# A change to a kernel

A Trainium2 kernel in raw Bass for eight cores. Each change is traced through the code before it is run; then its result is given, and at the end why.

## The inputs

From the reference program:

~~~python
D_MODEL = 2048
BATCH = 2
SEQ = 8192
DEPTH = 1
CHUNK = 64
D_MIX = D_MODEL
CONV_WIDTH = D_MIX // 2
CONV_HEADS = 8
CONV_HEAD_DIM = CONV_WIDTH // CONV_HEADS
CONV_K = 3
POOL_WIDTH = D_MIX - CONV_WIDTH
POOL_WINDOWS = (2, 4, 8, 16)
N_POOL_GROUPS = len(POOL_WINDOWS)
POOL_GROUP_DIM = POOL_WIDTH // N_POOL_GROUPS
IN_PROJ_WIDTH = 3 * CONV_WIDTH + POOL_WIDTH
D_FF = ((8 * D_MODEL // 3 + 255) // 256) * 256
EPS = 1e-6
kernel_name = "hybrid_shortconv_multiscale_pool_block"
def setup_inputs(seed: int = 0) -> dict:
    key = jax.random.key(seed)
    ks = jax.random.split(key, 16)
    L = DEPTH
    def nrm(k, shape, fan_in):
        return jax.random.normal(k, shape, jnp.float32) * (fan_in ** -0.5)
    def gain(k, shape):
        return 1.0 + 0.05 * jax.random.normal(k, shape, jnp.float32)
    return {
        "x": jax.random.normal(ks[0], (BATCH, SEQ, D_MODEL), jnp.float32),
        "ln_mix_pre": gain(ks[1], (L, D_MODEL)),
        "w_in": nrm(ks[2], (L, D_MODEL, IN_PROJ_WIDTH), D_MODEL),
        "conv_w": nrm(ks[3], (L, CONV_K, CONV_WIDTH), CONV_K),
        "pool_w": nrm(ks[4], (L, N_POOL_GROUPS, POOL_GROUP_DIM, POOL_GROUP_DIM), POOL_GROUP_DIM),
        "pool_scale": gain(ks[5], (L, POOL_WIDTH)),
        "w_out": nrm(ks[6], (L, D_MIX, D_MODEL), D_MIX),
        "ln_mix_post": gain(ks[7], (L, D_MODEL)),
        "ln_ffn_pre": gain(ks[8], (L, D_MODEL)),
        "w_gate": nrm(ks[9], (L, D_MODEL, D_FF), D_MODEL),
        "w_up": nrm(ks[10], (L, D_MODEL, D_FF), D_MODEL),
        "w_down": nrm(ks[11], (L, D_FF, D_MODEL), D_FF),
        "ln_ffn_post": gain(ks[12], (L, D_MODEL)),
    }
~~~

## The kernel

This version passes the check below. Parts that the changes do not touch are left out, as marked.

~~~python
import numpy as np
import concourse.bass as bass
import concourse.mybir as mybir
from concourse.bass_utils import run_bass_kernel_spmd
from contextlib import ExitStack
F32 = mybir.dt.float32
BF16 = mybir.dt.bfloat16
AF = mybir.ActivationFunctionType
ALU = mybir.AluOpType
N_CORES = 8
D = 2048
KC = 16
TT = 512
NTILE = 4
TOK = 2048
HALO = 16
DFF = 5632
FC = 44
EPS = 1e-6
NCONST = 160
C_G0, C_G1, C_G2, C_G3, C_CONV, C_PSC, C_INV = 0, 16, 32, 48, 64, 88, 96
STD_P = 3
class Count:
    def __init__(self, sem):
        self.sem, self.n, self.value = sem, 0, {}
    def tick(self, *events):
        self.n += 1
        for ev in events:
            self.value[ev] = self.n
        return 1
    def landed(self, *events):
        self.n += 16
        for ev in events:
            self.value[ev] = self.n
        return 16
    def at(self, *event):
        return self.value[event] if PASS["real"] else 1
    def has(self, *event):
        return event in self.value
PASS = {"real": False}
class Nothing:
    def then_inc(self, sem, n):
        return self
class Queue:
    def __init__(self, engine):
        self.engine, self.past = engine, {}
    def wait_ge(self, sem, value):
        if self.engine is None or self.past.get(sem.name, 0) >= value:
            return
        self.past[sem.name] = value
        self.engine.wait_ge(sem, value)
    def matmul(self, out, **kw):
        return self.engine.matmul(out, **kw) if self.engine is not None else Nothing()
    def activation(self, **kw):
        return self.engine.activation(**kw) if self.engine is not None else Nothing()
    def tensor_tensor(self, **kw):
        return self.engine.tensor_tensor(**kw) if self.engine is not None else Nothing()
    def tensor_scalar(self, **kw):
        return self.engine.tensor_scalar(**kw) if self.engine is not None else Nothing()
    def scalar_tensor_tensor(self, **kw):
        return self.engine.scalar_tensor_tensor(**kw) if self.engine is not None else Nothing()
    def memset(self, ap, value):
        return self.engine.memset(ap, value) if self.engine is not None else Nothing()
    def dma_start(self, **kw):
        return self.engine.dma_start(**kw) if self.engine is not None else Nothing()
class Ring:
    def __init__(self, slots):
        self.slots, self.turn, self.of, self.before, self.holder = list(slots), 0, {}, {}, {}
        self.kept = set()
    def take(self, *key, lo=0, keep=False):
        for _ in range(len(self.slots) + 1):
            if self.turn < lo:
                self.turn = lo
            s = self.slots[self.turn]
            self.turn = (self.turn + 1) % len(self.slots)
            if s not in self.kept:
                break
        else:
            raise RuntimeError("no buffer is free")
        if keep:
            self.kept.add(s)
        self.of[key], self.before[key] = s, self.holder.get(s)
        self.holder[s] = key
        return s
    def give(self, *key):
        self.kept.discard(self.of[key])
    def restart(self):
        self.turn, self.holder, self.kept = 0, {}, set()
def std_plan():
    plan, ns, nx, ng = {}, 0, 0, 0
    for m in range(1, 8 * STD_P + 1):
        st, x1, xg, closed = [], [], [], False
        if m >= 2:
            while ns < KC and 8.6 + 1.45 * ns < 1.73 * m:
                st.append(ns)
                ns += 1
                closed = ns == KC
            while nx < min(KC, ns + 4):
                x1.append(nx)
                nx += 1
            if ns == KC:
                for _ in range(3):
                    if ng < KC:
                        xg.append(ng)
                        ng += 1
        plan[m] = (st, closed, x1, xg)
    assert ns == KC
    return plan, list(range(ng, KC))
STD_PLAN, STD_REST = std_plan()
N_ACC = 3
J0 = 2
SEQ = [(par, j) for par in (0, 1) for j in range(J0)] + [(par, j) for j in range(J0, 8) for par in (0, 1)]
TAIL_PAIRS = [6, 7, 5, 0, 1, 2, 3, 4]
STEP = {pj: s for s, pj in enumerate(SEQ)}
POOLED = [s for s in range(16) if SEQ[s][1] % 2 == 1]
YP_AT = {s: s + 2 if SEQ[s][1] >= J0 or SEQ[s][0] == 1 else s + 1 for s in POOLED}
YP = {n: [s for s in POOLED if YP_AT[s] == n] for n in range(18)}
PST = {n: [s for s in POOLED if YP_AT[s] + 1 == n] for n in range(18)}
GROUPS = [(kind, f) for f in range(STD_P, 22) for kind in ("g", "u")]
NG = len(GROUPS)
NEXT_AT = {n + 14 * t + 1: (t, 2 * n) for t in range(2) for n in range(8)}
CONV_OUT_AT = [3, 4, 5, 7, 8, 9, 11, 12]
N_CONV_GU = 24
STD_F = [list(range(STD_P)), list(range(STD_P - 1, -1, -1))]
HALVES = [[(f, e2) for f in STD_F[par] for e2 in range(2)] for par in range(2)]
def std_unit(p, par, f, z):
    return ("std", p, par if f == 0 else 0, f, z)
# ... lines 128 to 141 left out
    slot, before, before_sums, before_isums, turn, holder = {}, {}, [], [], [0, 1, 2, 3, 4], {}
    for st in stages:
# ... lines 144 to 152 left out
        if st[0] in ("std", "gu"):
# ... lines 154 to 159 left out
STAGES, SLOT, BEFORE, BEFORE_SUMS, BEFORE_ISUMS = unit_stages()
PLACE = {st: n for n, st in enumerate(STAGES)}
def build_program():
    nc = bass.Bass("TRN2", target_bir_lowering=False)
    xt = nc.dram_tensor("xt", [NTILE, 128, KC, TT], F32, kind="ExternalInput").ap()
    xhalo_d = nc.dram_tensor("xhalo_d", [128, KC, HALO], F32, kind="ExternalInput").ap()
    consts_d = nc.dram_tensor("consts", [128, NCONST], F32, kind="ExternalInput").ap()
    w_in_d = nc.dram_tensor("wst_in", [16, 128, 4096], F32, kind="ExternalInput").ap()
    pool_w_d = nc.dram_tensor("pool_w", [4, 256, 256], F32, kind="ExternalInput").ap()
    w_out_d = nc.dram_tensor("wst_out", [8, 128, 4096], F32, kind="ExternalInput").ap()
    w_gu_d = nc.dram_tensor("wst_gu", [44, 128, 4096], F32, kind="ExternalInput").ap()
    w_dn_d = nc.dram_tensor("wst_dn", [8, 128, 11264], F32, kind="ExternalInput").ap()
    yT = nc.dram_tensor("yT", [NTILE, 128, KC, TT], F32, kind="ExternalOutput").ap()
    wo_bf = nc.dram_tensor("wo_bf", [8, 128, 4096], BF16, kind="Internal").ap()
    wd_bf = nc.dram_tensor("wd_bf", [8, 128, 11264], BF16, kind="Internal").ap()
    rsd = nc.dram_tensor("rsd", [2, 128, TT], F32, kind="Internal").ap()
    pool_w_v = pool_w_d.rearrange("g (kc p) j -> p g kc j", p=128)
    with ExitStack() as es:
        def sb(name, shape, dt):
            return es.enter_context(nc.sbuf_tensor(name, shape, dt))
        def count(name):
            return Count(es.enter_context(nc.semaphore(name)))
        XG = sb("XG", [128, 56, TT], BF16)
        F0 = sb("F0", [128, FC, TT], BF16)
        F1 = sb("F1", [128, FC, TT], BF16)
        units = [sb(f"unit{i}", [128, 4096], BF16) for i in range(5)]
        Tt = [sb(f"tt{i}", [128, TT], F32) for i in range(10)]
# ... lines 187 to 194 left out
        banks = [es.enter_context(nc.psum_tensor(f"bank{i}", [128, TT], F32)) for i in range(8)]
        mm, ac, dv = count("mm_done"), count("act_done"), count("vec_done")
        unit_in = [count(f"unit_in{i}") for i in range(5)]
        x_in = [[count(f"x{w}_in{i}") for i in range(8)] for w in range(2)]
# ... lines 199 to 213 left out
        def ps(*key):
            return banks[bank_ring.of[key]]
        def sqv(*key):
            i = sq_ring.of.get(key, 0)
            return Tt[7 + i // 2][:].bitcast(BF16)[:, (i % 2) * TT:(i % 2 + 1) * TT]
        def sc(*key):
            return Tt[sc_ring.of.get(key, 4)]
        def gt(*key):
            return Tt[gt_ring.of.get(key, 0)]
        def cst(c):
            return consts[:, c:c + 1]
        def f32v(ap):
            return ap.bitcast(F32).rearrange("p a b -> p (a b)")
        def xg(par, k):
            return XG[:, 16 * par + k, :]
        def mixed(par, k):
            if par == 0:
                return XG[:, 32 + k, :]
            return XG[:, 48 + k, :] if k < 8 else F0[:, k - 8, :]
        def ffv(par, i):
            if par:
                lo = 2 * i if i < 4 else 2 * i + 4
                return f32v(F0[:, lo:lo + 2, :])
            if i < 12:
                return f32v(XG[:, 32 + 2 * i:34 + 2 * i, :])
            return f32v(XG[:, 2 * i:2 * i + 2, :])
        def ffv2(par, n):
            if par == 0:
                t, lo = XG, 32 + 4 * n if n < 6 else 4 * n
            else:
                t, lo = F0, 4 * n if n < 2 else 4 * n + 4
            return t[:, lo:lo + 4, :].bitcast(F32).rearrange("p (k a) b -> p k (a b)", a=2)
        def xs(k, where=0):
            return f32v(F0[:, 12 + 2 * k:14 + 2 * k, :]) if where == 0 else f32v(XG[:, 16 + 2 * k:18 + 2 * k, :])
        def xs2(n, where=0):
            t = F0[:, 12 + 4 * n:16 + 4 * n, :] if where == 0 else XG[:, 16 + 4 * n:20 + 4 * n, :]
            return t.bitcast(F32).rearrange("p (k a) b -> p k (a b)", a=2)
        def x1v(i):
            return f32v(XG[:, 2 * i:2 * i + 2, :])
        def x1v2(n):
            return XG[:, 4 * n:4 * n + 4, :].bitcast(F32).rearrange("p (k a) b -> p k (a b)", a=2)
        def nxb(i):
            return f32v((F0, F1)[i // 2][:, 40 + 2 * (i % 2):42 + 2 * (i % 2), :])
        def mov(i):
            return f32v(F1[:, 2 * i:2 * i + 2, :])
        def wide(i):
            return f32v(F1[:, 32 + 3 * i:35 + 3 * i, :])[:, 0:528]
        def vbuf(par, j):
            return f32v(F0[:, 24:27, :])[:, 0:528] if par == 1 and j >= J0 else wide(1)
        def PL(i):
            return F1[:, 12 + i, :]
        poolw = F0[:, 8:12, :].rearrange("p a b -> p (a b)").rearrange("p (g k n) -> p g k n", g=4, k=2)
        def ffa(par, f):
            return (F0, F1)[par][:, f, :]
        def unit(st):
            return units[SLOT[st]]
        def unit_at(st):
            return unit_in[SLOT[st]]
        def quad(st, n):
            return unit(st)[:, 1024 * n:1024 * n + 1024]
        def SQ(z, n):
            return units[4][:, (2 * z + n) * 1024:(2 * z + n + 1) * 1024]
        def XB(lo):
            return XG[:, lo:lo + 8, :]
        IT1, IT2, IT3 = F0[:, 36:44, :], F1[:, 20:28, :], F0[:, 28:36, :]
        def IT4(lo, hi):
            if hi <= 4:
                return F1[:, 28 + lo:28 + hi, :]
            t = Tt[lo // 2 - 2][:].bitcast(BF16).rearrange("p (k n) -> p k n", n=TT)
            return t[:, lo % 2:lo % 2 + hi - lo, :]
        def csq(i):
            t = Tt[(3, 6)[(i // 2) % 2]][:].bitcast(BF16)
            return t[:, (i % 2) * TT:(i % 2 + 1) * TT]
        def tensor_program(q):
            def bank(*key, keep=False):
                b = bank_ring.take(*key, keep=keep)
                old = bank_ring.before[key]
                if old is not None and ac.has("bank", *old):
                    q.wait_ge(ac.sem, ac.at("bank", *old))
                if old is not None and dv.has("bank", *old):
                    q.wait_ge(dv.sem, dv.at("bank", *old))
                return banks[b]
            def unit_ready(st):
                q.wait_ge(unit_at(st).sem, unit_at(st).at(*st))
            def ones_mm(out, rhs, first, end):
                return q.matmul(out, lhsT=ones[:], rhs=rhs, start=first, stop=end)
            def first_norm(t):
                b = bank("x_stat", t, keep=True)
                for kc in range(KC):
                    src = ac if kc % 2 == 0 else dv
                    q.wait_ge(src.sem, src.at("x_sq", t, kc))
                    ones_mm(b[:], sqv("x_sq", t, kc), kc == 0, kc == KC - 1).then_inc(
                        mm.sem, mm.tick(("x_stat", t, kc), ("sq", "x_sq", t, kc)))
                bank_ring.give("x_stat", t)
            def in_stage(p):
                def cols(s):
                    j = SEQ[s][1]
                    u0, u1 = ("in", p, j, 0), ("in", p, j, 1)
                    return (("C", u0, 0), ("u", u0, 1), ("v", u1, 0), ("B", u1, 1))
                def wv(st, k, col):
                    o = (2 * col + k // 8) * 1024 + (k % 8) * 128
                    return unit(st)[:, o:o + 128]
                def halos(s, keep=False):
                    b = bank("halo", s, keep=keep)
                    q.wait_ge(dv.sem, dv.at("xgh"))
                    for hi, (name, st, col) in enumerate(cols(s)[:3]):
                        unit_ready(st)
                        for k in range(KC):
                            i = q.matmul(b[:, 16 * hi:16 * hi + HALO], lhsT=wv(st, k, col), rhs=xgh[:, k, :],
                                         start=k == 0, stop=k == KC - 1)
                    i.then_inc(mm.sem, mm.tick(("halo", s)))
                def M(s, part):
                    par, j = SEQ[s]
                    if p == 0 and s == 0:
                        if part == 1:
                            return
                        bs = {c[0]: bank("in", p, s, c[0]) for c in cols(s)}
                        for two in (cols(s)[:2], cols(s)[2:]):
                            unit_ready(two[0][1])
                            for k in range(KC):
                                q.wait_ge(dv.sem, dv.at("xg", p, par, k))
                                for name, st, col in two:
                                    i = q.matmul(bs[name][:], lhsT=wv(st, k, col), rhs=xg(par, k), start=k == 0, stop=k == KC - 1)
                                    if k == KC - 1:
                                        i.then_inc(mm.sem, mm.tick(("in", p, s, name)))
                    else:
                        for name, st, col in cols(s)[2 * part:2 * part + 2]:
                            b = bank("in", p, s, name)
                            unit_ready(st)
                            for k in range(KC):
                                q.wait_ge(dv.sem, dv.at("xg", p, par, k))
                                i = q.matmul(b[:], lhsT=wv(st, k, col), rhs=xg(par, k), start=k == 0, stop=k == KC - 1)
                            done = [("in", p, s, name)]
                            if par == 1 and name == "B":
                                done += [("unit", "in", p, j, 0), ("unit", "in", p, j, 1)]
                            i.then_inc(mm.sem, mm.tick(*done))
                    if p == 0 and par == 0 and part == 0:
                        halos(s)
                def stats(s):
                    for x in PST[s]:
                        pool_stats(p, x)
                    if s >= 1:
                        head_stats(p, s - 1)
                    for x in YP[s]:
                        pool_mm(p, x)
                def plain(s, col):
                    par, j = SEQ[s]
                    name, st, c = cols(s)[col]
                    b = bank("in", p, s, name)
                    unit_ready(st)
                    for k in range(KC):
                        i = q.matmul(b[:], lhsT=wv(st, k, c), rhs=xg(par, k), start=k == 0, stop=k == KC - 1)
                    done = [("in", p, s, name)]
                    if par == 1 and name == "B":
                        done.append(("unit", "in", p, j, 1))
                        if j == 7:
                            done.append(("in_done", p, 1))
                    i.then_inc(mm.sem, mm.tick(*done))
# ... lines 372 to 396 left out
                    q.wait_ge(dv.sem, dv.at("ic22", p, j))
                    product(a, quad(st, 3), lambda k: IT4(k, k + 1)[:, 0, :], False, ("in", p, s, "u"), ("unit", "in", p, j, 0))
                    bank_ring.give("ia", p, j)
                    plain(s, 3)
                    if p == 0:
                        bank_ring.give("halo", s)
                for s in range(16):
                    if SEQ[s][1] >= J0:
                        if SEQ[s][0] == 0:
                            seven(s)
                        else:
                            plain(s, 2)
                            stats(s)
                            plain(s, 3)
                        continue
                    M(s, 0)
                    stats(s)
                    if p == 0 and s == 1:
                        first_norm(1)
                    if p == 1 and s == 0:
                        acc_stats("rs3", 0, 1)
                    M(s, 1)
            def head_stats(p, s):
                par, j = SEQ[s]
                b = bank("hst", p, s)
                q.wait_ge(ac.sem, ac.at("y_sq", p, s))
                ones_mm(b[:], sqv("y_sq", p, s), True, True).then_inc(mm.sem, mm.tick(("hst", p, s), ("sq", "y_sq", p, s)))
            def pool_mm(p, s):
                par, j = SEQ[s]
                g = j // 2
                for e2 in range(2):
                    b = bank("yp", p, s, e2)
                    q.wait_ge(dv.sem, dv.at("pl", p, par, j))
                    q.wait_ge(poolw_in.sem, poolw_in.at("poolw", p))
                    for k in range(2):
                        i = q.matmul(b[:], lhsT=poolw[:, g, k, e2 * 128:(e2 + 1) * 128], rhs=PL(4 * par + (2 * g + k) % 4),
                                     start=k == 0, stop=k == 1)
                    i.then_inc(mm.sem, mm.tick(("yp", p, s, e2)))
            def pool_stats(p, s):
                b = bank("pst", p, s)
                for e2 in range(2):
                    q.wait_ge(ac.sem, ac.at("yp_sq", p, s, e2))
                    ones_mm(b[:], sqv("yp_sq", p, s, e2), e2 == 0, e2 == 1).then_inc(
                        mm.sem, mm.tick(("pst", p, s, e2), ("sq", "yp_sq", p, s, e2)))
            def acc_stats(what, p, par):
                b = bank(what, p, par)
                q.wait_ge(dv.sem, dv.at("acc_out", what, p, par))
                ones_mm(b[:], sqv("acc_out", what, p, par), True, True).then_inc(
                    mm.sem, mm.tick((what, p, par), ("sq", "acc_out", what, p, par)))
            def chain_stat(p, par, i):
                b = bank("cst", p, par, keep=True) if i == 0 else ps("cst", p, par)
                q.wait_ge(ac.sem, ac.at("x1_sq", p, par, i))
                ones_mm(b[:], csq(i), i == 0, i == KC - 1).then_inc(mm.sem, mm.tick(("cst", p, par, i)))
                if i == KC - 1:
                    bank_ring.give("cst", p, par)
            def out_tile(p, par):
                def block(i, lo, hi):
                    st = ("out", p, par, i // 2)
                    b = bank("out", p, par, i, keep=hi < KC) if lo == 0 else ps("out", p, par, i)
                    unit_ready(st)
                    w = unit(st)[:, :].rearrange("p (k n) -> p k n", n=256)
                    for k in range(lo, hi):
                        q.wait_ge(dv.sem, dv.at("mixed", p, par, k))
                        inst = q.matmul(b[:], lhsT=w[:, k, (i % 2) * 128:(i % 2 + 1) * 128], rhs=mixed(par, k),
                                        start=k == 0, stop=k == KC - 1)
                    if hi == KC:
                        bank_ring.give("out", p, par, i)
                        inst.then_inc(mm.sem, mm.tick(("out", p, par, i), ("unit", *st)))
# ... lines 465 to 485 left out
            def std_tile(p, par):
                m = 0
                for f in STD_F[par]:
                    for e2 in range(2):
                        for z in range(2):
# ... lines 491 to 493 left out
                            for h in range(2):
# ... lines 495 to 500 left out
                                if par == 0:
# ... lines 502 to 504 left out
                                    for x in STD_PLAN[m][0]:
                                        chain_stat(p, 1, x)
            def product(b, lhs, rhs, first, *done):
                for k in range(8):
                    i = q.matmul(b[:], lhsT=lhs[:, k * 128:(k + 1) * 128], rhs=rhs(k),
                                 start=first and k == 0, stop=k == 7, skip_group_check=not first)
                i.then_inc(mm.sem, mm.tick(*done))
            def xgk(lo):
                return lambda k: XG[:, lo + k, :]
            def gu_fast(p):
                for n in range(NG + 1):
# ... lines 516 to 542 left out
                    if p == 0 and n - 3 in NEXT_AT and NEXT_AT[n - 3][1] == KC - 2:
                        t = NEXT_AT[n - 3][0]
                        b = bank("nx_stat", t)
                        q.wait_ge(dv.sem, dv.at("nx_acc", t))
                        ones_mm(b[:], sqv("nx_acc", t), True, True).then_inc(mm.sem, mm.tick(("nx_stat", t), ("sq", "nx_acc", t)))
            def dn_tile(p, par):
                for c in range(8):
# ... lines 550 to 583 left out
        def scalar_program(q):
            def act(func, out, in_, *done, scale=1.0, bias=0.0):
                if func == AF.Copy:
                    return q.activation(out=out, in_=in_, func=func).then_inc(ac.sem, ac.tick(*done))
                return q.activation(out=out, in_=in_, func=func, scale=scale, bias=bias).then_inc(ac.sem, ac.tick(*done))
            def rsqrt(bank_key, n, out, *done):
                cols = out.shape[1]
                act(AF.Ln, out, ps(*bank_key)[:, 0:cols], ("bank", *bank_key), scale=1.0 / n, bias=EPS)
                q.wait_ge(ac.sem, ac.n)
                act(AF.Exp, out, out, *done, scale=-0.5)
            def sq_take(*key, lo=0):
                sq_ring.take(*key, lo=lo)
                old = sq_ring.before[key]
                if old is not None:
                    src = mm if mm.has("sq", *old) else dv
                    q.wait_ge(src.sem, src.at("sq", *old))
                return sqv(*key)
            def sc_take(*key):
                sc_ring.take(*key)
                old = sc_ring.before[key]
                if old is not None:
                    q.wait_ge(dv.sem, dv.at("sc", *old))
                return sc(*key)
            def gt_take(*key):
                gt_ring.take(*key)
                old = gt_ring.before[key]
                if old is not None:
                    q.wait_ge(dv.sem, dv.at("gt", *old))
                return gt(*key)
            def first_norm(t):
                for kc in range(KC):
                    if kc % 2 == 0:
                        out = sq_take("x_sq", t, kc)
                        q.wait_ge(x_in[0][kc // 2].sem, x_in[0][kc // 2].at("x", t, kc // 2))
                        act(AF.Square, out, xs(kc), ("x_sq", t, kc))
                    else:
                        sq_ring.take("x_sq", t, kc)
                q.wait_ge(mm.sem, mm.at("x_stat", t, KC - 1))
                rsqrt(("x_stat", t), D, Tt[t][:], ("x_rs", t))
            def heads(p, s):
                out = sc_take("head", p, s)
                q.wait_ge(mm.sem, mm.at("hst", p, s))
                rsqrt(("hst", p, s), 128, out[:], ("head", p, s))
            def pool_evac(p, s):
                for e2 in range(2):
                    q.wait_ge(mm.sem, mm.at("yp", p, s, e2))
                    if s > POOLED[0]:
                        q.wait_ge(dv.sem, dv.at("pool", p, POOLED[POOLED.index(s) - 1], e2))
                    act(AF.Copy, mov(4 + e2), ps("yp", p, s, e2)[:], ("yp", p, s, e2))
                    out = sq_take("yp_sq", p, s, e2)
                    act(AF.Square, out, ps("yp", p, s, e2)[:], ("yp_sq", p, s, e2), ("bank", "yp", p, s, e2))
            def pools(p, s):
                out = sc_take("pool", p, s)
                q.wait_ge(mm.sem, mm.at("pst", p, s, 1))
                rsqrt(("pst", p, s), 256, out[:], ("pool_rs", p, s))
            def in_stage(p):
                def folds(s):
                    par, j = SEQ[s]
                    if j >= J0 and par == 0:
                        q.wait_ge(mm.sem, mm.at("iP1", p, j))
                        q.wait_ge(dv.sem, dv.at("cu", p, s - 1))
                        act(AF.Copy, mov(0), ps("ia", p, j)[:], ("is1", p, j))
                        q.wait_ge(mm.sem, mm.at("iP5", p, j))
                        act(AF.Copy, Tt[9][:], ps("ib", p, j)[:], ("is5", p, j))
                        q.wait_ge(mm.sem, mm.at("iP6", p, j))
                        act(AF.Copy, Tt[6][:], ps("ia", p, j)[:], ("ih2", p, j))
# ... lines 650 to 673 left out
                def E1(s):
# ... lines 675 to 679 left out
                    elif s >= 1:
                        q.wait_ge(dv.sem, dv.at("pl", p, *SEQ[3 if s > 3 else s - 1]))
                    if p == 1 and s == 2 * J0 + 1:
                        q.wait_ge(y_out[5].sem, y_out[5].at("y", 0, 1, 5))
# ... lines 684 to 698 left out
                def y_square(s):
                    out = sq_take("y_sq", p, s)
                    q.wait_ge(dv.sem, dv.at("y", p, s))
                    act(AF.Square, out, mov(2 + s % 2), ("y_sq", p, s))
                if p == 1:
                    q.wait_ge(dv.sem, dv.at("xg", 1, 1, KC - 1))
                for s in range(16):
                    if p == 0 and s == 1:
# ... lines 707 to 721 left out
            def acc_rsqrt(what, p, par, out):
                q.wait_ge(mm.sem, mm.at(what, p, par))
                rsqrt((what, p, par), D, out[:], (what, p, par))
            def evac(what, p, par, i, out):
                key = (what, p, par, i)
                q.wait_ge(mm.sem, mm.at(*key))
                if i == 0:
                    act(AF.Square, Tt[2][:], ps(*key)[:], ("e_sq", *key))
                else:
                    sq = sq_take("e_sq", *key)
                    act(AF.Square, sq, ps(*key)[:], ("e_sq", *key))
                act(AF.Copy, out, ps(*key)[:], ("e", *key), ("bank", *key))
                if i == KC - 1:
                    sq_ring.take("acc_out", {"out": "rs1", "dn": "rs3"}[what], p, par)
# ... lines 736 to 750 left out
            def chain_sq(p, par, i):
                if i >= 4:
                    q.wait_ge(mm.sem, mm.at("cst", p, par, i - 4))
                q.wait_ge(dv.sem, dv.at("x1", p, par, i))
                act(AF.Square, csq(i), xs(i, par), ("x1_sq", p, par, i))
            def chain_rsqrt(p, par):
                q.wait_ge(mm.sem, mm.at("cst", p, par, KC - 1))
                rsqrt(("cst", p, par), D, Tt[1][:], ("rs2", p, par))
# ... lines 759 to 778 left out
                def silu(n):
                    f, e2 = HALVES[par][n]
                    if n >= 2:
                        f0, e0 = HALVES[par][n - 2]
                        q.wait_ge(dv.sem, dv.at("ff", p, par, 2 * f0 + e0))
                    elif par == 1:
                        q.wait_ge(dv.sem, dv.at("ff", p, 0, 4 + n))
                    q.wait_ge(mm.sem, mm.at("std", p, par, f, e2, 0))
                    act(AF.Silu, Tt[(4, 9)[n % 2]][:], ps("std", p, par, f, e2, 0)[:], ("silu", p, par, n),
                        ("bank", "std", p, par, f, e2, 0))
# ... lines 789 to 804 left out
                def fin(n, bank_key, idx):
                    if GROUPS[n][0] == "g":
                        act(AF.Silu, gt_take("gsilu", p, n, idx)[:], ps(*bank_key)[:], ("gsilu", p, n, idx), ("bank", *bank_key))
# ... lines 808 to 846 left out
            def evac_dn(p, par, i):
                if i == 0:
                    if par == 0:
                        q.wait_ge(dv.sem, dv.at("ff", p, 0, FC - 1))
                        q.wait_ge(rs_io[1].sem, rs_io[1].at("rs_out", 1))
                    else:
                        q.wait_ge(dv.sem, dv.at("acc_out", "rs3", p, 0))
                evac("dn", p, par, i, ffv(par, i))
            def dn_tile(p, par):
                for c in range(8):
                    if par == 1 and c == 0:
                        acc_rsqrt("rs3", p, 0, Tt[3])
                    if c >= 1:
                        evac_dn(p, par, 2 * c - 2)
                        evac_dn(p, par, 2 * c - 1)
                evac_dn(p, par, 14)
                evac_dn(p, par, 15)
# ... lines 864 to 878 left out
            acc_rsqrt("rs3", 1, 1, Tt[3])
        def vector_program(q):
            def tt(out, in0, in1, op, *done):
                return q.tensor_tensor(out=out, in0=in0, in1=in1, op=op).then_inc(dv.sem, dv.tick(*done))
            def stt(out, in0, scalar, in1, op1, *done):
                return q.scalar_tensor_tensor(out=out, in0=in0, scalar=scalar, in1=in1, op0=ALU.mult, op1=op1).then_inc(
                    dv.sem, dv.tick(*done))
            def own():
                q.wait_ge(dv.sem, dv.n)
            def first_norm(t):
                for kc in range(1, KC, 2):
                    old = sq_ring.before.get(("x_sq", t, kc))
                    if old is not None:
                        src = mm if mm.has("sq", *old) else ac
                        q.wait_ge(src.sem, src.at("sq", *old))
                    q.wait_ge(x_in[0][kc // 2].sem, x_in[0][kc // 2].at("x", t, kc // 2))
                    tt(sqv("x_sq", t, kc), xs(kc), xs(kc), ALU.mult, ("x_sq", t, kc))
                q.wait_ge(ac.sem, ac.at("x_rs", t))
                for kc in range(KC):
                    stt(xg(t, kc), xs(kc), cst(C_G0 + kc), Tt[t][:], ALU.mult, ("xg", 0, t, kc))
            def heads(p, s):
                par, j = SEQ[s]
                q.wait_ge(ac.sem, ac.at("head", p, s))
                q.wait_ge(dv.sem, dv.at("y", p, s))
                tt(mixed(par, j), mov(2 + s % 2), sc("head", p, s)[:], ALU.mult, ("mixed", p, par, j), ("sc", "head", p, s))
            def pools(p, s):
                par, j = SEQ[s]
                q.wait_ge(ac.sem, ac.at("pool_rs", p, s))
                for e2 in range(2):
                    c = j - 1 + e2
                    if p == 1 and par == 1 and c < 8:
                        q.wait_ge(y_out[c // 4].sem, y_out[c // 4].at("y", 0, 1, c // 4))
                    stt(mixed(par, 8 + c), mov(4 + e2), cst(C_PSC + c), sc("pool", p, s)[:], ALU.mult,
                        ("mixed", p, par, 8 + c), ("pool", p, s, e2), ("sc", "pool", p, s))
            def window_sums(p, s):
# ... lines 914 to 942 left out
            def in_stage(p):
                cu, pp = wide(0), mov(1)
                def E0(s):
# ... lines 946 to 958 left out
                    if s >= 1 and 2 * p + SEQ[s - 1][0] < NTILE - 1:
                        q.wait_ge(ac.sem, ac.at("carry_cu", 2 * p + SEQ[s - 1][0], SEQ[s - 1][1]))
                    if s >= 1:
                        q.wait_ge(dv.sem, dv.at("pp", p, s - 1))
# ... lines 963 to 967 left out
                    own()
                    q.tensor_scalar(out=pp, in0=cu[:, 2:2 + TT], scalar1=cst(C_CONV + 16 + j), scalar2=None, op0=ALU.mult).then_inc(
                        dv.sem, dv.tick(("pp0", p, s)))
                    if t > 0:
# ... lines 972 to 976 left out
                def gate(s):
                    q.wait_ge(mm.sem, mm.at("in", p, s, "B"))
                    if s >= 2:
                        q.wait_ge(ac.sem, ac.at("y_sq", p, s - 2))
                    q.wait_ge(dv.sem, dv.at("pp", p, s))
                    if s >= 2:
                        q.wait_ge(dv.sem, dv.at("mixed", p, *SEQ[s - 2]))
                    tt(mov(2 + s % 2), pp, ps("in", p, s, "B")[:], ALU.mult, ("y", p, s), ("bank", "in", p, s, "B"))
                    if SEQ[s][1] < J0:
                        window_sums(p, s)
                def sums_a(j):
                    st, z = ("in", p, j, 0), j % 2
                    q.wait_ge(unit_at(st).sem, unit_at(st).at(*st))
                    if j >= J0 + 2:
                        q.wait_ge(mm.sem, mm.at("iP6", p, j - 2))
                    tt(SQ(z, 0), quad(st, 2), quad(st, 3), ALU.add, ("iS1", p, j))
                    own()
                    tt(SQ(z, 1), SQ(z, 0), quad(st, 0), ALU.subtract, ("iS2", p, j))
# ... lines 995 to 1019 left out
                        q.wait_ge(dv.sem, dv.at("xg", p, 1, KC - 1))
# ... lines 1021 to 1073 left out
            def chain_scale(p, par, i):
                stt(mov(i), mov(i), cst(C_G1 + i), Tt[0][:], ALU.mult, ("ms", p, par, i))
            def chain_start(p, par):
                q.wait_ge(ac.sem, ac.at("rs1", p, par))
                q.wait_ge(ac.sem, ac.at("e", "out", p, par, 0))
                chain_scale(p, par, 0)
            def chain_x1(p, par, i):
                if i + 1 < KC:
                    q.wait_ge(ac.sem, ac.at("e", "out", p, par, i + 1))
                    chain_scale(p, par, i + 1)
                q.wait_ge(x_in[par][i // 2].sem, x_in[par][i // 2].at("x", 2 * p + par, i // 2, "r"))
                q.wait_ge(dv.sem, dv.at("ms", p, par, i))
                tt(xs(i, par), mov(i), xs(i, par), ALU.add, ("x1", p, par, i))
            def chain_xf(p, par, i):
                q.wait_ge(ac.sem, ac.at("rs2", p, par))
                if par == 1:
                    q.wait_ge(x1_out[1][i // 4].sem, x1_out[1][i // 4].at("x1", p, 1, i // 4))
                q.wait_ge(dv.sem, dv.at("x1", p, par, i))
                if par == 1 and i >= 1:
                    q.wait_ge(dv.sem, dv.at("xf", p, 1, i // 2))
                stt(xg(par, i), xs(i, par), cst(C_G2 + i), Tt[1][:], ALU.mult, ("xf", p, par, i))
# ... lines 1095 to 1114 left out
                def gated(n):
                    f, e2 = HALVES[par][n]
                    q.wait_ge(mm.sem, mm.at("std", p, par, f, e2, 1))
                    q.wait_ge(ac.sem, ac.at("silu", p, par, n))
                    tt(ffa(par, 2 * f + e2), ps("std", p, par, f, e2, 1)[:], Tt[(4, 9)[n % 2]][:], ALU.mult,
                       ("ff", p, par, 2 * f + e2), ("std_end", p, par), ("bank", "std", p, par, f, e2, 1))
# ... lines 1121 to 1147 left out
                def sums_a(n):
                    st, z = ("gu", p, n), n % 2
                    q.wait_ge(unit_at(st).sem, unit_at(st).at(*st))
                    if n >= 2:
                        q.wait_ge(mm.sem, mm.at("P6", p, n - 2))
                    tt(SQ(z, 0), quad(st, 2), quad(st, 3), ALU.add, ("S1", p, n))
                    own()
                    tt(SQ(z, 1), SQ(z, 0), quad(st, 0), ALU.subtract, ("S2", p, n))
                    tt(quad(st, 2), quad(st, 0), quad(st, 2), ALU.subtract, ("S3", p, n))
                def sums_b(n):
                    st = ("gu", p, n)
                    q.wait_ge(mm.sem, mm.at("P1", p, n))
                    q.wait_ge(dv.sem, dv.at("S3", p, n))
                    tt(quad(st, 0), quad(st, 1), SQ(n % 2, 1), ALU.subtract, ("S4", p, n))
                def fin(n, bank_key, idx, par, f):
                    if GROUPS[n][0] == "u":
                        q.wait_ge(ac.sem, ac.at("gsilu", p, n - 1, idx))
                        tt(ffa(par, f), ps(*bank_key)[:], gt("gsilu", p, n - 1, idx)[:], ALU.mult, ("ff", p, par, f),
                           ("bank", *bank_key), ("gt", "gsilu", p, n - 1, idx))
# ... lines 1167 to 1215 left out
            def tail_start(p, par):
                q.wait_ge(ac.sem, ac.at("rs3", p, par))
            def tail_scale(p, par, i):
                q.wait_ge(ac.sem, ac.at("e", "dn", p, par, i))
                stt(ffv(par, i), ffv(par, i), cst(C_G3 + i), Tt[3][:], ALU.mult, ("fs", p, par, i))
            def tail_add(i):
                q.wait_ge(dv.sem, dv.at("fs", 1, 1, i))
                q.wait_ge(x1_back[i // 2].sem, x1_back[i // 2].at("x1", i // 2))
                tt(x1v(i), ffv(1, i), x1v(i), ALU.add, ("y", i))
            def next_x(t, n, i):
                q.wait_ge(chunk_in[i].sem, chunk_in[i].at("op", t, n))
                q.wait_ge(rs_io[t].sem, rs_io[t].at("rs_in", t))
                stt(xg(t, n), Tt[i][:], cst(C_G0 + n), Tt[t][:], ALU.mult, ("xg", 1, t, n))
# ... lines 1229 to 1269 left out
        def gpsimd_program(q):
            state = {"load": 0, "conv": 0}
            def load(st):
# ... lines 1273 to 1283 left out
                    src = w_in_d[2 * st[2] + st[3]]
                elif st[0] == "out":
                    src = wo_bf[st[3]]
                    q.wait_ge(CONV_OF("wo", st[3]).sem, CONV_OF("wo", st[3]).at("wo", st[3]))
                elif st[0] == "std":
                    src = w_gu_d[2 * st[3] + st[4]]
                elif st[0] == "gu":
                    src = w_gu_d[2 * STD_P + st[2]]
                else:
                    size = 4096 if st[4] < 2 else 3072
                    src = wd_bf[st[3]][:, st[4] * 4096:st[4] * 4096 + size]
                    for i in range(4):
                        q.wait_ge(CONV_OF("wd", st[3], i).sem, CONV_OF("wd", st[3], i).at("wd", st[3], i))
                if PLACE[st] == 0:
                    q.wait_ge(x_in[0][4].sem, x_in[0][4].at("x", 0, 4))
                elif PLACE[st] < 4:
                    q.wait_ge(x_in[0][6].sem, x_in[0][6].at("x", 0, 6))
                b = 2048 if size == 4096 else 1024
                q.dma_start(out=unit(st)[:, 0:size].rearrange("p (a b) -> p a b", b=b),
                            in_=src.rearrange("p (a b) -> p a b", b=b)).then_inc(unit_in[s].sem, unit_in[s].landed(st))
            def done(*used):
                for st in used:
                    gone.add(st)
                while state["load"] < len(STAGES):
                    st = STAGES[state["load"]]
                    if BEFORE[st] is not None and BEFORE[st] not in gone:
                        return
                    load(st)
                    state["load"] += 1
            def convert(dst, src, *key):
                c = conv[state["conv"] % 4]
                conv_at[key] = state["conv"] % 4
                state["conv"] += 1
                if c.n:
                    q.wait_ge(c.sem, c.n)
                q.dma_start(out=dst, in_=src).then_inc(c.sem, c.landed(key))
            def CONV_OF(*key):
                return conv[conv_at.get(key, 0)]
            def load_pw(p):
                if p == 1:
                    q.wait_ge(mm.sem, mm.at("dn", 0, 0, KC - 1))
                q.dma_start(out=poolw, in_=pool_w_v).then_inc(poolw_in.sem, poolw_in.landed(("poolw", p)))
            def conv_out(u):
                convert(wo_bf[u].rearrange("p (a b) -> p a b", b=2048), w_out_d[u].rearrange("p (a b) -> p a b", b=2048), "wo", u)
            def conv_dn(u):
                c, i = divmod(u, 4)
                convert(wd_bf[c][:, i * 2816:(i + 1) * 2816].rearrange("p (a b) -> p a b", b=1408),
                        w_dn_d[c][:, i * 2816:(i + 1) * 2816].rearrange("p (a b) -> p a b", b=1408), "wd", c, i)
            def add_y(p, par, n):
                q.wait_ge(x1_out[par][n].sem, x1_out[par][n].at("x1", p, par, n))
                q.wait_ge(dv.sem, dv.at("fs", p, par, 2 * n + 1))
                q.dma_start(out=yT[2 * p + par][:, 2 * n:2 * n + 2, :], in_=ffv2(par, n), accum_op=ALU.add).then_inc(
                    y_out[n].sem, y_out[n].landed(("y", p, par, n)))
# ... lines 1337 to 1379 left out
        def sync_program(q):
            def load_x(t, n, where, *ev):
                c = x_in[where][n]
                q.dma_start(out=xs2(n, where), in_=xt[t][:, 2 * n:2 * n + 2, :]).then_inc(c.sem, c.landed(ev))
            def store_x1(p, par, n):
                q.wait_ge(dv.sem, dv.at("x1", p, par, 2 * n + 1))
                c = x1_out[par][n]
                q.dma_start(out=yT[2 * p + par][:, 2 * n:2 * n + 2, :], in_=xs2(n, par)).then_inc(c.sem, c.landed(("x1", p, par, n)))
            def reload_x1(n):
                q.wait_ge(x1_out[1][n].sem, x1_out[1][n].at("x1", 1, 1, n))
                c = x1_back[n]
                q.dma_start(out=x1v2(n), in_=yT[3][:, 2 * n:2 * n + 2, :]).then_inc(c.sem, c.landed(("x1", n)))
            def store_y(n):
                q.wait_ge(dv.sem, dv.at("y", 2 * n + 1))
                q.dma_start(out=yT[3][:, 2 * n:2 * n + 2, :], in_=x1v2(n)).then_inc(y_end[n].sem, y_end[n].landed(("y", n)))
            def load_chunk(t, kc, i, *ev):
                q.dma_start(out=Tt[i][:], in_=xt[t][:, kc, :]).then_inc(chunk_in[i].sem, chunk_in[i].landed(ev))
            q.dma_start(out=consts[:], in_=consts_d).then_inc(consts_in.sem, consts_in.landed(("consts",)))
            q.dma_start(out=xhalo[:], in_=xhalo_d).then_inc(halo_in.sem, halo_in.landed(("halo",)))
            for n in range(8):
                load_x(0, n, 0, "x", 0, n)
            for n in range(8):
                q.wait_ge(dv.sem, dv.at("xg", 0, 0, 2 * n + 1))
                load_x(1, n, 0, "x", 1, n)
            for p in range(2):
                if p == 0:
                    for n in range(3):
                        q.wait_ge(dv.sem, dv.at("xg", 0, 1, 2 * n + 1))
                        load_x(0, n, 0, "x", 0, n, "r")
                else:
                    for n in range(3):
                        q.wait_ge(y_out[n + 2].sem, y_out[n + 2].at("y", 0, 1, n + 2))
                        load_x(2, n, 0, "x", 2, n, "r")
                q.wait_ge(mm.sem, mm.at("in_done", p, 1))
                for n in (4, 5, 6, 7, 3):
                    if n == 3:
                        q.wait_ge(dv.sem, dv.at("pl", p, 1, 7))
                        if p == 0:
                            q.wait_ge(ac.sem, ac.at("carry_v", 1, 7))
# ... lines 1419 to 1428 left out
                if p == 0:
                    q.wait_ge(x1_out[0][7].sem, x1_out[0][7].at("x1", 0, 0, 7))
                    q.wait_ge(dv.sem, dv.at("xf", 0, 0, KC - 1))
                    for n in range(32):
                        if n >= 4:
                            q.wait_ge(ac.sem, ac.at("nx_sq", *divmod(n - 4, KC)))
                        if n == KC:
                            q.wait_ge(ac.sem, ac.at("nx_rs", 0))
                            q.dma_start(out=rsd[0], in_=Tt[7][:]).then_inc(rs_io[0].sem, rs_io[0].landed(("rs_out", 0)))
                        c = next_in[n % 4]
                        q.dma_start(out=nxb(n % 4), in_=xt[2 + n // KC][:, n % KC, :]).then_inc(
                            c.sem, c.landed(("nx", n // KC, n % KC)))
                    q.wait_ge(ac.sem, ac.at("nx_rs", 1))
                    q.dma_start(out=rsd[1], in_=Tt[7][:]).then_inc(rs_io[1].sem, rs_io[1].landed(("rs_out", 1)))
                    q.wait_ge(dv.sem, dv.at("ff", 0, 0, FC - 1))
                    for t in range(2):
                        q.wait_ge(rs_io[t].sem, rs_io[t].at("rs_out", t))
                        q.dma_start(out=Tt[t][:], in_=rsd[t]).then_inc(rs_io[t].sem, rs_io[t].landed(("rs_in", t)))
                    for n in range(KC):
                        if n >= 2:
                            q.wait_ge(dv.sem, dv.at("xg", 1, 0, n - 2))
                        load_chunk(2, n, (6, 9)[n % 2], "op", 0, n)
                if p == 1:
# ... lines 1452 to 1456 left out
                if p == 0:
                    for n in range(KC):
                        q.wait_ge(dv.sem, dv.at("xg", 1, 1, n - 4) if n >= 4 else dv.at("xg", 1, 0, KC - 1))
                        load_chunk(3, n, (4, 5, 6, 9)[n % 4], "op", 1, n)
            for n in range(N_ACC, 8):
# ... lines 1462 to 1480 left out
        def _(e):
            sync_program(Queue(e))
        @block.gpsimd
        def _(e):
            gpsimd_program(Queue(e))
        @block.tensor
        def _(e):
            tensor_program(Queue(e))
        @block.scalar
        def _(e):
            scalar_program(Queue(e))
        @block.vector
        def _(e):
            vector_program(Queue(e))
    return nc
_PROGRAM = None
def _host_layout(x, ln_mix_pre, w_in, conv_w, pool_w, pool_scale, w_out, ln_mix_post,
# ... lines 1498 to 1506 left out
    def stage_major(w, ncol):
        K, N = w.shape
        return np.ascontiguousarray(
            w.reshape(K // 128, 128, N // ncol, ncol).transpose(2, 1, 0, 3).reshape(N // ncol, 128, (K // 128) * ncol))
# ... lines 1511 to 1517 left out
    def pk(v):
        return np.asarray(v, f32).reshape(-1, 128).T
# ... lines 1520 to 1531 left out
        xt = np.ascontiguousarray(
            x[b, q * TOK:(q + 1) * TOK, :].reshape(NTILE, TT, KC, 128).transpose(0, 3, 2, 1))
# ... lines 1534 to 1536 left out
        cst = base.copy()
# ... lines 1538 to 1544 left out
def kernel(x, ln_mix_pre, w_in, conv_w, pool_w, pool_scale, w_out, ln_mix_post,
# ... lines 1546 to 1549 left out
    if _PROGRAM is None:
        _PROGRAM = build_program()
# ... lines 1552 to 1559 left out
~~~

## The check

Each version is built for the chip and then run in the instruction-level simulator with its race detector on. The run must end, and the outputs must be finite and agree with the reference within bounds. A version can fail by a data race, a semaphore race, a deadlock, NaN or inf, wrong values, a read of memory that it has not written, or a refusal by the build. The simulator fills memory that was never written with NaN and refuses most reads of bytes that still belong to an earlier tile. The race detector takes semaphore waits and drains, with what follows from them, as order. Queue order serves between TensorE's matmuls and transposes, except in the row-tile case below; on another engine it does not order a compute instruction's write after an earlier compute instruction's read, whatever the distance. It also counts as data races, when nothing orders them, two engines on one PSUM bank and 32-partition quadrant, reads included; two matmuls from different row tiles of one tiling mode into one bank and quadrant; and two Pool instructions in which different Q7 cores both read or both write the same 16 partitions, the cores being counted from each operand's start partition. A wait on an engine's compute instruction covers its earlier compute instructions. Most reads of SBUF or PSUM bytes last written under another tensor's name are refused, padding included.

## Change 1, to the kernel above

~~~diff
--- before.py
+++ after.py
@@ -109,7 +109,7 @@
 STD_PLAN, STD_REST = std_plan()
 N_ACC = 3
 J0 = 2
-SEQ = [(par, j) for par in (0, 1) for j in range(J0)] + [(par, j) for j in range(J0, 8) for par in (0, 1)]
+SEQ = [(par, j) for j in range(8) for par in (0, 1)]
 TAIL_PAIRS = [6, 7, 5, 0, 1, 2, 3, 4]
 STEP = {pj: s for s, pj in enumerate(SEQ)}
 POOLED = [s for s in range(16) if SEQ[s][1] % 2 == 1]
@@ -248,6 +248,12 @@
         def xs2(n, where=0):
             t = F0[:, 12 + 4 * n:16 + 4 * n, :] if where == 0 else XG[:, 16 + 4 * n:20 + 4 * n, :]
             return t.bitcast(F32).rearrange("p (k a) b -> p k (a b)", a=2)
+        def xo(n, blocks):
+            lo = 2 * n
+            t = XG[:, 36 + lo:36 + lo + 2 * blocks, :] if n < 10 else F1[:, lo:lo + 2 * blocks, :]
+            return t.bitcast(F32).rearrange("p (k a) b -> p k (a b)", a=2)
+        def x0(t, k):
+            return xs(k) if t == 0 else xo(k, 1)[:, 0, :]
         def x1v(i):
             return f32v(XG[:, 2 * i:2 * i + 2, :])
         def x1v2(n):
@@ -352,7 +358,7 @@
                 def stats(s):
                     for x in PST[s]:
                         pool_stats(p, x)
-                    if s >= 1:
+                    if s >= 1 and (p, s) != (0, 1):
                         head_stats(p, s - 1)
                     for x in YP[s]:
                         pool_mm(p, x)
@@ -409,10 +415,11 @@
                             stats(s)
                             plain(s, 3)
                         continue
+                    if p == 0 and s == 1:
+                        head_stats(p, 0)
+                        first_norm(1)
                     M(s, 0)
                     stats(s)
-                    if p == 0 and s == 1:
-                        first_norm(1)
                     if p == 1 and s == 0:
                         acc_stats("rs3", 0, 1)
                     M(s, 1)
@@ -614,8 +621,8 @@
                 for kc in range(KC):
                     if kc % 2 == 0:
                         out = sq_take("x_sq", t, kc)
-                        q.wait_ge(x_in[0][kc // 2].sem, x_in[0][kc // 2].at("x", t, kc // 2))
-                        act(AF.Square, out, xs(kc), ("x_sq", t, kc))
+                        q.wait_ge(x_in[t][kc // 2].sem, x_in[t][kc // 2].at("x", t, kc // 2))
+                        act(AF.Square, out, x0(t, kc), ("x_sq", t, kc))
                     else:
                         sq_ring.take("x_sq", t, kc)
                 q.wait_ge(mm.sem, mm.at("x_stat", t, KC - 1))
@@ -891,11 +898,11 @@
                     if old is not None:
                         src = mm if mm.has("sq", *old) else ac
                         q.wait_ge(src.sem, src.at("sq", *old))
-                    q.wait_ge(x_in[0][kc // 2].sem, x_in[0][kc // 2].at("x", t, kc // 2))
-                    tt(sqv("x_sq", t, kc), xs(kc), xs(kc), ALU.mult, ("x_sq", t, kc))
+                    q.wait_ge(x_in[t][kc // 2].sem, x_in[t][kc // 2].at("x", t, kc // 2))
+                    tt(sqv("x_sq", t, kc), x0(t, kc), x0(t, kc), ALU.mult, ("x_sq", t, kc))
                 q.wait_ge(ac.sem, ac.at("x_rs", t))
                 for kc in range(KC):
-                    stt(xg(t, kc), xs(kc), cst(C_G0 + kc), Tt[t][:], ALU.mult, ("xg", 0, t, kc))
+                    stt(xg(t, kc), x0(t, kc), cst(C_G0 + kc), Tt[t][:], ALU.mult, ("xg", 0, t, kc))
             def heads(p, s):
                 par, j = SEQ[s]
                 q.wait_ge(ac.sem, ac.at("head", p, s))
@@ -1296,8 +1303,10 @@
                         q.wait_ge(CONV_OF("wd", st[3], i).sem, CONV_OF("wd", st[3], i).at("wd", st[3], i))
                 if PLACE[st] == 0:
                     q.wait_ge(x_in[0][4].sem, x_in[0][4].at("x", 0, 4))
+                elif PLACE[st] == 1:
+                    q.wait_ge(x_in[0][6].sem, x_in[0][6].at("x", 0, 6))
                 elif PLACE[st] < 4:
-                    q.wait_ge(x_in[0][6].sem, x_in[0][6].at("x", 0, 6))
+                    q.wait_ge(x_in[1][5].sem, x_in[1][5].at("x", 1, 5))
                 b = 2048 if size == 4096 else 1024
                 q.dma_start(out=unit(st)[:, 0:size].rearrange("p (a b) -> p a b", b=b),
                             in_=src.rearrange("p (a b) -> p a b", b=b)).then_inc(unit_in[s].sem, unit_in[s].landed(st))
@@ -1398,9 +1407,11 @@
             q.dma_start(out=xhalo[:], in_=xhalo_d).then_inc(halo_in.sem, halo_in.landed(("halo",)))
             for n in range(8):
                 load_x(0, n, 0, "x", 0, n)
+            first = ("in", 0, 0, 0)
+            q.wait_ge(unit_at(first).sem, unit_at(first).at(*first))
             for n in range(8):
-                q.wait_ge(dv.sem, dv.at("xg", 0, 0, 2 * n + 1))
-                load_x(1, n, 0, "x", 1, n)
+                q.dma_start(out=xo(2 * n, 2), in_=xt[1][:, 2 * n:2 * n + 2, :]).then_inc(
+                    x_in[1][n].sem, x_in[1][n].landed(("x", 1, n)))
             for p in range(2):
                 if p == 0:
                     for n in range(3):
~~~

### Trace

1. Hunks in order.
- `SEQ` becomes (0,0),(1,0),(0,1),(1,1),(0,2),… Only steps 1 and 2 swap; `STEP`, `POOLED`, `YP_AT`, `YP` and `PST` follow.
- `xo` is a new view on XG and F1, and `x0` gives `xs` for tile 0 and `xo` for tile 1.
- `stats` skips `head_stats` at (p, s) = (0, 1).
- TensorE runs `head_stats(p, 0)` and `first_norm(1)` before `M(1, 0)`.
- ScalarE and VectorE `first_norm` read `x_in[t]` and `x0(t, kc)`.
- `load` gates place 1 on `x_in[0][6]` and places 2 and 3 on `x_in[1][5]`.
- Sync waits for unit ("in",0,0,0), then loads tile 1 through `xo` on `x_in[1]`, with no per-chunk wait on xg.

2. View bounds. `xo(2n, 2)` with n = 0 is XG[36:40]; with n = 4, lo = 16 and it is XG[52:56], the last four of 56 rows. With n = 5 it is F1[20:24], and with n = 7 F1[28:32]. The reader `x0(1, 9)` is XG[54:56], `x0(1, 11)` is F1[22:24], and `x0(1, 15)` is F1[30:32]. After bitcast each row has 256 float32, so a pair gives [128,1,512] and `[:,0,:]` gives [128,512]. Writer and readers agree under the same tensor names, and all are SBUF operands for DMA, ScalarE and VectorE.

3. Does anything write those bytes before tile 1 is read? In the input stage the printed F1 users are mov(0..5) at rows 0–11, PL at 12–19, and wide(0), wide(1) at 32–37. IT2 (20–27) and IT4 (28–31) belong to j ≥ 2. In XG, `xg` fills rows 0–31 and mixed(0,0) is row 32, below 36. The body of `window_sums` is partly left out, so its scratch rows cannot be listed here.

4. Are later writes ordered after the norm's reads? The first mixed write inside the region is `heads(0,1)`, into XG[48]. It waits for `ac.at("head", 0, 1)`, behind hst, y_sq, y, and then the B matmul of step 1, which waits `dv.at("xg", 0, 1, k)` up to k = 15. ScalarE's Square reads precede `x_rs`, on which VectorE waits before writing xg. The chain therefore reaches both readers by semaphores. `pools` for step 2 writes XG[40] and XG[41] through `pool_rs`; the mm count behind it lies after M(1,·) on TensorE, so the same wait is covered. For IT2 and IT4 the printed `q.wait_ge(dv.sem, dv.at("xg", p, 1, KC - 1))` stands among the VectorE lines, its surroundings left out.

5. Semaphores. `x_in[1][n]` now has 16 for ("x",1,n) and 32 for the later "r" load. That later load fills XG[16:48], which holds xg(1) and mixed(0); the loop that includes it follows `in_done`. Waits for 16 on ScalarE and VectorE precede xg(1), hence `in_done`. GpSimd's wait on `x_in[1][5]` precedes the loads of places 2 and 3; their use on TensorE again precedes `in_done`. `x_in[0][n]` loses its middle increment, and `Count` recomputes "r" as 32. The "r" loads of n < 3 keep `dv.at("xg", 0, 1, 2n+1)`, which follows the last read of tile 0.

6. Sync's new wait. `landed(st)` stores the key ("in",0,0,0) and `at(*first)` looks up that tuple. A second load into this slot needs the unit released by B of step (1,0), which needs tile 1, which sync loads after its wait. The next increment is thus ordered behind the wait.

7. Can the start deadlock? Place 0 needs only `x_in[0][4]`, issued before sync's wait. Places 2 and 3 need tile 1, issued after it. A cycle requires ("in",0,0,0) at place 2 or later; `unit_stages` is partly left out, but `M(0, 0)` uses j = 0 first, and nothing printed puts it later.

8. TensorE at s = 1. `head_stats(0, 0)` waits y_sq(0,0); `first_norm(1)` waits x_sq; then M(1,0) waits xg(0,1). In the earlier order head_stats(0) also stood before first_norm(1), so ScalarE had to give y_sq(0) before waiting on x_stat(1). The skip in `stats` removes the duplicate for exactly (0,1); (1,1) still runs through `stats`.

9. Question: do ScalarE and VectorE run first_norm(1) before their step-1 evacuation? Step 1 used tile 0 before; now it needs xg(0,1). ScalarE's `if p == 0 and s == 1:` opens the loop body, ahead of any later `E1(s)` there, but its body is left out. VectorE's call site is left out entirely. If E0(1) preceded first_norm(1) on VectorE, the queues would stall for ever. The printed lines do not show that order, so this remains the open risk.

10. Banks. Supposing eight in turn after x_stat(0): C, u, v, B and halo of step 0, then hst(0), then x_stat(1) kept and given back. Step 1 then reuses x_stat(0) and step 0's banks, released by `rsqrt` and the step-0 evacuations. `bank` waits for either engine's release event. The ring's slots are left out, and no printed key takes a bank before its holder can be freed.

11. Pool schedule. POOLED begins 2, 3, 6, 7. `YP_AT[2]` = 3 and PST is 4; `YP_AT[3]` = 5 and PST is 6; steps 6 and 7 remain 8/9 and 9/10. `pool_evac` for 3 waits `dv.at("pool", 0, 2, e2)`, whose statistics come at step 4, one step earlier. Step 4 goes through `seven`, now with a PST entry; step 10 already has such an entry (7), so an even step with one is not a new shape. `seven` is partly left out.

12. Shared wide(1). `E1(1)` waits `pl` of SEQ[0] = (0,0), E1(2) of (1,0), E1(3) of (0,1); for s > 3 `SEQ[3]` is (1,1) in both orders. Step 1 now needs the carry of step 0 directly. VectorE prints the wait `carry_cu` for SEQ[s-1], here tile 0, j = 0, the needed one. The ScalarE carry copies are left out; adjacent (0,j),(1,j) steps already occur at j ≥ 2. The gate s == 5 for F0[24:27] still meets (1,2).

13. Second half. With p = 1, mixed(1,0) at XG[48] is written one step sooner. ScalarE first waits `dv.at("xg", 1, 1, KC - 1)`, so both tiles of xg exist. The y(0,0,4) add reads XG[48:52]; no printed line waits for it by name, and its call is in left-out lines. mixed(1,8) and mixed(1,9) keep the printed `y_out` wait, still in `pools` for step 3.

14. Weighing. No fault follows from a printed line. The riskiest new access is tile 1 in XG[36:56] and F1[20:32], closed against later mixed writes by `q.wait_ge(dv.sem, dv.at("xg", p, par, k))` in M(1). The remaining danger is a deadlock from the unseen VectorE and ScalarE order at step 1, possible but not shown; next comes a race with an unseen scratch buffer. The forecast is that the version passes.

Verdict before the run: it passes the check (chance of passing: 69 in 100).

### Result

The version passed the check. It also gave the right result on a Trainium2 chip.

## Why change 1 passed

A near version failed with a semaphore race:

~~~text
SemaphoreRace: SP (I-62) increments semaphore 113:x0_in5 from 16 to 32 and is not ordered after Activation (I-13594)'s wait for it >= 16, which can be met by SP (I-53) (incremented it to 16) and also by this update: on hardware the wait may pass after either.
~~~

From that version to this one:

~~~diff
--- before.py
+++ after.py
@@ -359,5 +359,5 @@
                     for x in PST[s]:
                         pool_stats(p, x)
-                    if s >= 1:
+                    if s >= 1 and (p, s) != (0, 1):
                         head_stats(p, s - 1)
                     for x in YP[s]:
@@ -417,4 +417,5 @@
                         continue
                     if p == 0 and s == 1:
+                        head_stats(p, 0)
                         first_norm(1)
                     M(s, 0)
@@ -621,5 +622,5 @@
                     if kc % 2 == 0:
                         out = sq_take("x_sq", t, kc)
-                        q.wait_ge(x_in[0][kc // 2].sem, x_in[0][kc // 2].at("x", t, kc // 2))
+                        q.wait_ge(x_in[t][kc // 2].sem, x_in[t][kc // 2].at("x", t, kc // 2))
                         act(AF.Square, out, x0(t, kc), ("x_sq", t, kc))
                     else:
@@ -898,5 +899,5 @@
                         src = mm if mm.has("sq", *old) else ac
                         q.wait_ge(src.sem, src.at("sq", *old))
-                    q.wait_ge(x_in[0][kc // 2].sem, x_in[0][kc // 2].at("x", t, kc // 2))
+                    q.wait_ge(x_in[t][kc // 2].sem, x_in[t][kc // 2].at("x", t, kc // 2))
                     tt(sqv("x_sq", t, kc), x0(t, kc), x0(t, kc), ALU.mult, ("x_sq", t, kc))
                 q.wait_ge(ac.sem, ac.at("x_rs", t))
@@ -1306,5 +1307,5 @@
                     q.wait_ge(x_in[0][6].sem, x_in[0][6].at("x", 0, 6))
                 elif PLACE[st] < 4:
-                    q.wait_ge(x_in[0][5].sem, x_in[0][5].at("x", 1, 5))
+                    q.wait_ge(x_in[1][5].sem, x_in[1][5].at("x", 1, 5))
                 b = 2048 if size == 4096 else 1024
                 q.dma_start(out=unit(st)[:, 0:size].rearrange("p (a b) -> p a b", b=b),
@@ -1411,5 +1412,5 @@
             for n in range(8):
                 q.dma_start(out=xo(2 * n, 2), in_=xt[1][:, 2 * n:2 * n + 2, :]).then_inc(
-                    x_in[0][n].sem, x_in[0][n].landed(("x", 1, n)))
+                    x_in[1][n].sem, x_in[1][n].landed(("x", 1, n)))
             for p in range(2):
                 if p == 0:
~~~

The change removes `q.wait_ge(dv.sem, dv.at("xg", 0, 0, 2 * n + 1))` from the sync queue. That wait kept tile 1's increment of the shared counter behind every tile-0 wait on ScalarE and VectorE, because xg of tile 0 follows `x_rs`. The new wait on unit `("in", 0, 0, 0)` gives no such order, because in the printed lines its load waits on the Pool queue only for a tile-0 chunk to land (`x_in[0][4]` at place 0), and for nothing that ScalarE or VectorE has done.

What keeps the version clear of this semaphore race is `x_in[1][n].sem, x_in[1][n].landed(("x", 1, n))`, with readers on `x_in[t]` and the load gate on `x_in[1][5]`. The two `head_stats` hunks also differ between the versions; they reorder TensorE only and touch no `x_in` counter, so they do not bear on this message, and no run shows what they change by themselves.

In the near version, tile 1 incremented `x_in[0][n]`. The message names `x0_in5`: SP I-53 takes it to 16, I-62 to 32, and Activation I-13594 waits for 16. Among the printed ScalarE lines only `first_norm` waits on `x_in`, so this is the wait before tile 0's Square at kc = 10; tile 1's value there would be 32. I-62 lies nine after I-53, which fits eight loads and one wait.

What the message reports breaks this rule: an increment that can also meet an earlier wait must be ordered after it, or after the increments that the wait counted. The Trainium skill's DMA page gives the chip hazard: two DMAs in flight on one semaphore can fill the count before the first has landed. The near version on a chip: not run.

The trace in hindsight. Step 5 decided it for this semaphore race: it gives tile 1 its own 16 on `x_in[1][n]`, lists the later increments to 32, and places each earlier wait ahead of them through xg(1) and `in_done`. The near version lacks that order on `x_in[0][5]`, and its wait on the unit does not order tile 1's increment there after tile 0's either, which is its fault. Step 14 names the buffers, not the counters, as the riskiest access.

Steps 3, 4, 5, 6, 7, 9, 10, 11, 12 and 13 rested partly on left-out lines; in step 5 these hold tile 1's "r" load. For the simulator, the pass settles step 9's doubt about the ScalarE and VectorE order at step 1, and step 3's about `window_sums` scratch. The chip run shows only that one run gave the right result.

To carry over. When a change drops the wait between two loads that share a completion semaphore, check that every wait for the first count is ordered before the second increment, that the second increment is ordered after the first, or that the second load counts on a semaphore of its own with all its readers moved.
